# A change to a kernel

A Trainium2 kernel in raw Bass. Each change is traced through the code before it is run; then its result is given, and at the end why.

## The inputs

From the reference program:

~~~python
D_MODEL = 1024
BATCH = 1
SEQ = 256
DEPTH = 2
N_EVEN = (DEPTH + 1) // 2
N_ODD = DEPTH // 2
A_WIDTH = D_MODEL // 2
A_GROUP = 128
A_GROUPS = A_WIDTH // A_GROUP
A_CHUNK = 128
LN_EPS = 1e-5
B_WIDTH = D_MODEL // 2
B_HEAD = 64
B_HEADS = B_WIDTH // B_HEAD
LORA_W = 64
LORA_A = 64
LORA_G = 128
GN_EPS = 64e-5
SHIFT_W = 3 * B_WIDTH + LORA_W + LORA_A + LORA_G
EVEN_IN = 2 * A_WIDTH + SHIFT_W
C_HEAD = 64
C_HEADS = D_MODEL // C_HEAD
C_PATTERNS = ((128, 1), (512, 4), (2048, 16))
Q_BLOCK = 128
NEG_INF = -1e30
D_FF = 2816
CONV_WIDTH = 3
RMS_EPS = 1e-6
N_EVEN_2 = (DEPTH + 1) // 2
N_ODD_2 = DEPTH // 2
N_SUB = 3
FFN_RES = 0.5
D_FF_2 = ((8 * D_MODEL // 3 + 127) // 128) * 128
POOL_WINDOWS = (2, 4, 8, 16)
POOL_GROUPS = len(POOL_WINDOWS)
POOL_DIM = D_MODEL // 2
POOL_GROUP_DIM = POOL_DIM // POOL_GROUPS
D_SSM = D_MODEL
SSD_HEADDIM = 64
SSD_HEADS = D_SSM // SSD_HEADDIM
SSD_GROUPS = 2
D_STATE = 128
CONV_K = 4
CONV_DIM = D_SSM + 2 * SSD_GROUPS * D_STATE
def setup_inputs(seed=0):
    out = dict(first_inputs(seed))
    for name, value in second_inputs(seed + 1).items():
        if name != "x":
            out[name + "_2"] = value
    for name, value in third_inputs(seed + 2).items():
        if name != "x":
            out[name + "_3"] = value
    return out
def setup_inputs(seed=0):
    import zlib
    import numpy as np
    out = dict(_drawn_inputs(seed))
    spreads = {}
    factors = {'ev_ln_g': 5.213,
     'ev_ln_b': 4.75,
     'ev_b_s': 3.521,
     'ev_w2': 6.523,
     'ev_a0': 2.914,
     'ev_k_k': 8.0,
     'ev_k_a': 6.025,
     'ev_gn_g': 6.441,
     'ev_gn_b': 5.47,
     'od_norm': 8.0,
     'pool_scale_2': 5.388,
     'ssd_conv_b_2': 6.823,
     'ssd_d_2': 6.97,
     'ssd_norm_g_2': 3.486,
     'mla_q_norm_g_2': 8.0,
     'mla_kv_norm_g_2': 7.605,
     'gla_out_norm_3': 3.205,
     'conv_b_3': 4.033}
    for name, (base, spread) in spreads.items():
        noise = np.random.default_rng([zlib.crc32(name.encode()), seed]).standard_normal(out[name].shape)
        drawn = base * np.exp(spread * noise) if base else spread * noise
        out[name] = jnp.asarray(drawn.astype(out[name].dtype))
    for name, factor in factors.items():
        out[name] = (out[name] * factor).astype(out[name].dtype)
    return out
~~~

## The kernel

This version passes the check below. Parts that the changes do not touch are left out, as marked.

~~~python
from contextlib import ExitStack
import numpy as np
import concourse.bass as bass
from concourse import mybir
F32 = mybir.dt.float32
F32R = mybir.dt.float32r
I32 = mybir.dt.int32
ALU = mybir.AluOpType
ACT = mybir.ActivationFunctionType
P = 128
T = 256
NCH = T // P
D = 1024
KD = D // P
# ... lines 15 to 19 left out
HALF_E = float(np.exp(-0.5))
STREAM = [
    ("ev_in", "A", 11), ("ev_out", "B", 4), ("ffn0", "F", 33),
    ("qkv", "A", 12), ("od_out", "B", 4), ("ffn1", "F", 33),
    ("ffn2", "F", 33), ("ab_in", "A", 13), ("ab_out", "B", 6), ("ffn3", "F", 33),
# ... lines 25 to 31 stand in the diff
    BASE[_n] = UNITS
    UNITS += _c
VECS = [
    ("ev_norm", 8), ("ev_ln_g", 4), ("ev_ln_b", 4), ("ev_mu", 14), ("ev_a0", 4), ("ev_k_k", 4), ("ev_k_a", 4),
    ("ev_r_k", 4), ("ev_gn_g", 4), ("ev_gn_b", 4), ("ff_norm0", 8), ("ff_norm1", 8), ("od_norm", 8),
    ("final_norm", 8),
    ("norm_g_2", 48), ("mod_b_2", 144), ("pool_scale_2", 4), ("ssd_conv_w_2", 48), ("ssd_conv_b_2", 12),
    ("ssd_d_2", 8), ("ssd_norm_g_2", 8), ("mla_q_norm_g_2", 6), ("mla_kv_norm_g_2", 2), ("final_norm_g_2", 8),
# ... lines 40 to 49 left out
CONSTS = [("tri", 256), ("ident", 128), ("ones", 128), ("blk64", 128), ("eps", 4)]
CCOL = {}
_v = 0
for _n, _c in CONSTS:
# ... lines 54 to 60 stand in the diff
    c[:, 0:128], c[:, 128:256] = s <= t, s < t
    c[:, CCOL["ident"]:CCOL["ident"] + P] = np.eye(P)
    c[:, CCOL["ones"]:CCOL["ones"] + P] = 1
    c[:, CCOL["blk64"]:CCOL["blk64"] + P] = (s // 64) == (t // 64)
    for e, j in EPS_COL.items():
        c[:, CCOL["eps"] + j] = e
# ... lines 67 to 75 left out
    bias = np.where(many > 0, np.log(np.maximum(many, 1)) * 8.0, -1e30)
    out["dil"] = np.concatenate([bias[:P, :P], bias[P:]], 1)
    bias = np.where(d >= 0, 0.0, -1e30)
# ... lines 79 to 88 left out
    out["ssd"] = np.concatenate([np.tile(cnt, (P, 1)), sel.reshape(P, -1)], 1)
# ... lines 90 to 99 left out
class Steps:
# ... lines 101 to 107 left out
    def at(self, name):
        return self.known[name] if self.known is not None else 1
def three_blocks(nc, dram, out, counts):
    S = Steps(counts)
    stack = ExitStack()
    with stack:
        def sb(name, shape, dt=F32):
            return stack.enter_context(nc.sbuf_tensor(name, shape, dt))
        def sem(name):
            return stack.enter_context(nc.semaphore(name))
        ring = sb("ring", [P, SLOTS, UNIT])
        w_hi = sb("w_hi", [P, SLOTS, UNIT], F32R)
        w_lo = sb("w_lo", [P, SLOTS, UNIT], F32R)
        x = sb("x", [P, KD, T])
# ... lines 122 to 127 stand in the diff
        const = sb("const", [P, NCONST])
        mod = sb("mod", [P, 144])
        modg = sb("modg", [P, 48])
        modr = sb("modr", [P, 48])
        mixed_size = 21504
        below = sb("below_mix", [P, 768])
        with ExitStack() as over:
# ... lines 135 to 138 left out
            g_hi = over.enter_context(nc.sbuf_tensor("g_hi", [P, KF, T], F32R))
            g_lo = over.enter_context(nc.sbuf_tensor("g_lo", [P, KF, T], F32R))
        with ExitStack() as over:
            over.enter_context(nc.sbuf_tensor("below", [P, mixed_size - 8 * T], F32))
            e_hi = over.enter_context(nc.sbuf_tensor("e_hi", [P, 4, T], F32R))
            e_lo = over.enter_context(nc.sbuf_tensor("e_lo", [P, 4, T], F32R))
        with ExitStack() as over:
            p_hi = over.enter_context(nc.sbuf_tensor("p_hi", [P, KD, T], F32R))
            over.enter_context(nc.sbuf_tensor("below_a", [P, T], F32))
            a_hi = over.enter_context(nc.sbuf_tensor("a_hi", [P, 4, T], F32R))
            a_lo = over.enter_context(nc.sbuf_tensor("a_lo", [P, 4, T], F32R))
            over.enter_context(nc.sbuf_tensor("below_p", [P, 10752 - 17 * T], F32))
            p_lo = over.enter_context(nc.sbuf_tensor("p_lo", [P, KD, T], F32R))
        with ExitStack() as over:
            over.enter_context(nc.sbuf_tensor("below_o", [P, 9728], F32))
            o_hi = over.enter_context(nc.sbuf_tensor("o_hi", [P, KD, T], F32R))
            o_lo = over.enter_context(nc.sbuf_tensor("o_lo", [P, KD, T], F32R))
        with ExitStack() as over:
            over.enter_context(nc.sbuf_tensor("below_n", [P, 17408], F32))
# ... lines 158 to 162 left out
        ps = [stack.enter_context(nc.psum_tensor(f"ps{i}", [P, 512], F32)) for i in range(8)]
# ... lines 164 to 175 left out
        def after(name):
            return steps[name.split(":")[0]], S.at(name)
        def step(name):
            S.mark(name)
            return steps[name.split(":")[0]], 1
# ... lines 181 to 184 left out
        def V(name, j=0, n=1):
            return vec[:, VCOL[name] + j:VCOL[name] + j + n]
# ... lines 187 to 198 left out
        ones, ident, blk64, tri = C("ones"), C("ident"), C("blk64"), C("tri", 256)
        eps_at = {e: const[:, CCOL["eps"] + j:CCOL["eps"] + j + 1] for e, j in EPS_COL.items()}
# ... lines 201 to 210 left out
        def hi(act, n, i=0):
            if not isinstance(i, int) or n < UNITS:
# ... lines 213 to 215 left out
                act.activation(w_hi[:, n % SLOTS], ring[:, n % SLOTS], ACT.Copy).then_inc(hi_ready, 1)
# ... lines 217 to 233 left out
        def a_unit(pe, n, bank, i=0, blocks=2, ks=KD, parts=None, mid=None):
            pe.wait_ge(lo_ready[n % SLOTS], n // SLOTS + 1 + i)
            s = n % SLOTS
            if parts:
                for k in range(ks):
                    pe.wait_ge(*after(f"act:{parts}.hi{k}"))
                    for b in range(2):
                        c, o = (2 * k + b) * P, ps[bank][:, b * T:(b + 1) * T]
                        pe.matmul(o, w_hi[:, s, c:c + P], h_hi[:, k], start=b == 0 and k == 0, stop=False,
                                  skip_group_check=True)
                        pe.matmul(o, w_lo[:, s, c:c + P], h_hi[:, k], start=False, stop=False, skip_group_check=True)
                for k in range(ks):
                    if k % 2 == 0:
                        pe.wait_ge(*after(f"dve:{parts}.lo{k // 2}"))
                    for b in range(2):
                        c, o = (2 * k + b) * P, ps[bank][:, b * T:(b + 1) * T]
                        done = pe.matmul(o, w_hi[:, s, c:c + P], h_lo[:, k], start=False, stop=b == 1 and k == ks - 1,
                                         skip_group_check=True)
# ... lines 252 to 273 left out
        def b_unit(pe, n, i, a_hi, a_lo, first, last, tag=None, far=False, banks=(2, 3, 4, 5), mid=None):
# ... lines 275 to 280 left out
            for kk, b in tiles:
# ... lines 282 to 284 left out
                done = product(pe, down_block(b, far, banks), (w_hi[:, s, c:c + P], w_lo[:, s, c:c + P]), a_hi(kk), a_lo(kk),
                               first and kk == 0 and (b % 2 == 0 or far and b == 7), last and kk == 1 and b % 2 == 1,
                               skip_group_check=True)
# ... lines 288 to 290 left out
        def norm_act(act, tag, src, kb, size, eps, ready, shift=None, dst=0, split=True, between=None):
# ... lines 292 to 297 left out
        def square_tiles(tag, kb):
            return [(0, 2), (2, 2), (4, 2), (6, 1), (7, 1)] if tag in STAGES else [(k, 2) for k in range(0, kb, 2)]
        def norm_act_squares(act, tag, src, kb, eps, ready, dst=0):
            for q, (k, n) in enumerate(square_tiles(tag, kb)):
                for w in ready(q):
                    act.wait_ge(*w)
                act.activation(hf[:, dst + k:dst + k + n], src[:, k:k + n], ACT.Square).then_inc(*step(f"act:{tag}.sq{q}"))
                if q == 0:
# ... lines 306 to 311 stand in the diff
            for k in range(kb):
                act.wait_ge(*after(f"dve:{tag}.h{k}"))
                src, dest = hf[:, dst + k], h_hi[:, dst + k]
                done = act.activation(dest, src, ACT.Copy) if shift is None else \
                    act.activation(dest, src, ACT.Identity, bias=shift(k))
                done.then_inc(*step(f"act:{tag}.hi{k}"))
# ... lines 318 to 323 stand in the diff
                                   ALU.add).then_inc(*step(f"pool:{tag}.pair{q}"))
        def keep_warm(pe, n, bank=1):
            for _ in range(n):
                pe.matmul(ps[bank][:, 0:T], ones, tri, start=True, stop=True)
        def norm_pe(pe, tag, kb, dst=0):
            if tag not in STAGES:
                norm_pe_sums(pe, tag, kb, dst)
# ... lines 331 to 336 stand in the diff
                    done = pe.matmul(sums[:, c:c + 1], hf[:, k, c * P:(c + 1) * P], ones[:, 0:1],
                                     start=k == 0 and c == 0, stop=k == 4 and c == 1, skip_group_check=True)
                if k == 0:
                    keep_warm(pe, 1, warm)
            done.then_inc(*step(f"pe:{tag}.ss"))
# ... lines 342 to 347 stand in the diff
                if k % 2 == 0:
                    pe.wait_ge(*after(f"act:{tag}.sq{k // 2}"))
                for c in range(NCH):
                    done = pe.matmul(ps[sums][:, c:c + 1], hf[:, dst + k, c * P:(c + 1) * P], ones[:, 0:1],
                                     start=k == 0 and c == 0, stop=k == kb - 1 and c == 1, skip_group_check=True)
            done.then_inc(*step(f"pe:{tag}.ss"))
        def norm_pe_over(pe, tag):
            over = norm_banks(tag)[1]
            pe.wait_ge(*after(f"dve:{tag}.rstd"))
            for c in range(NCH):
                done = pe.matmul(ps[over][:, c * P:(c + 1) * P], rtok[:, c:c + 1].broadcast_to([P, P]), ident,
                                 start=True, stop=True)
            done.then_inc(*step(f"pe:{tag}.over"))
        def norm_dve(dve, tag, src, kb, gain, shift=None, dst=0, split=True, to=None):
            norm_dve_root(dve, tag)
# ... lines 363 to 369 stand in the diff
            for k in range(kb):
                dve.scalar_tensor_tensor(out=hf[:, dst + k] if to is None else to[:, k], in0=src[:, k],
                                         scalar=gain(k), in1=rstd_over, op0=ALU.mult,
                                         op1=ALU.mult).then_inc(*step(f"dve:{tag}.h{k}"))
            for q in range(kb // 2 if split else 0):
                dve.wait_ge(*after(f"act:{tag}.hi{2 * q + 1}"))
                k = dst + 2 * q
                if shift is None:
                    done = dve.tensor_tensor(h_lo[:, k:k + 2], hf[:, k:k + 2], h_hi[:, k:k + 2], ALU.subtract)
                else:
                    for j in range(2):
                        done = dve.scalar_tensor_tensor(out=h_lo[:, k + j], in0=hf[:, k + j], scalar=shift(k + j),
                                                        in1=h_hi[:, k + j], op0=ALU.add, op1=ALU.subtract)
# ... lines 383 to 388 stand in the diff
                far = tag.startswith("ffn")
                dve.wait_ge(*(after(f"pe:{tag}.b{q}") if q < 3 + far else (unit_done, last_unit + 1)))
                banks = DOWN_BANKS.get(tag, (2, 3, 4, 5))
                for b in range(k, k + n):
                    o = down_block(b, far, banks)
                    if factor is None and n == 1:
                        done = dve.tensor_tensor(x[:, b], o, x[:, b], ALU.add)
# ... lines 396 to 401 left out
                done.then_inc(*step(f"dve:{tag}.res{q}"))
            if between is not None:
                lo_half(dve, between, 1)
        def b_stage_pe(pe, name, waits, tag, shift=0, begin=0):
# ... lines 406 to 450 left out
        def a_stage_act(act, name, off, ch, tok=None, by_token=0, half_last=False, behind={}):
            b = BASE[name]
            def one(n, i):
                act.wait_ge(unit_done, n + 1 + i * 3)
                act.activation(mix[:, bass.ds(off + (n - b) * 512 + i * 1536, 512)], ps[(n - b) % 3][:],
                               ACT.Copy).then_inc(z_free, 1)
                hi(act, n + SLOTS, i)
            groups(act, name, 0, ch - half_last, one)
            if half_last:
                n = b + ch - 1
                act.wait_ge(unit_done, n + 1)
                act.activation(mix[:, off + (ch - 1) * 512:off + (ch - 1) * 512 + T], ps[(n - b) % 3][:, 0:T],
                               ACT.Copy).then_inc(z_free, 1)
                hi(act, n + SLOTS)
            for l in range(ch, ch + by_token):
                act.wait_ge(unit_done, b + l + 1)
                act.activation(tok(l - ch), ps[l % 3][:].rearrange("p (c n) -> p c n", c=2),
                               ACT.Copy).then_inc(z_free, 1)
# ... lines 469 to 478 left out
        FFN_TURNS = 9
# ... lines 480 to 485 left out
        def mod_dve(dve, name, j, turn, i):
# ... lines 487 to 492 left out
            if j == each - 1:
                dve.wait_ge(m_done, u + 1 + i * each)
                c, n = 2 * (u + 1 - each), 2 * each
                dve.tensor_tensor(mod[:, bass.ds(c + i * n, n)], m_sum[:, 0:n],
                                  vec[:, bass.ds(VCOL["mod_b_2"] + c + i * n, n)], ALU.add).then_inc(m_part, 1)
                dve.wait_ge(m_part, MOD_TURN[name][0] + turn + 1 + i)
        MOD_GAINS = {"ffn1": (0, (0,)), "ffn2": (0, (1, 2)), "ffn3": (1, (0,)), "ffn4": (1, (1, 2))}
        def mod_gains(dve, name):
# ... lines 501 to 508 stand in the diff
        def ffn_order(eng, name, up, down):
            b = BASE[name]
            up(0, b, 0), up(1, b + 1, 0)
# ... lines 512 to 536 left out
        def ffn_act(act, name):
            f = int(name[3:])
            conv = name in conv_ffns
            def up(m, n, i):
                e = m % 2
                act.wait_ge(unit_done, n + 1 + i * 3)
                if conv:
# ... lines 544 to 547 left out
                    for half in range(2):
                        done = act.activation(acc[:, e, half], ps[e][:, half * T:(half + 1) * T], ACT.Identity,
                                              scale=vat("fcw" + name[3:], 88 + 22 * half + m + i * 2),
                                              bias=vat("fcb" + name[3:], 22 * half + m + i * 2))
# ... lines 552 to 562 left out
                act.activation(dst, gf[:, e], ACT.Copy).then_inc(ghi_done, 1)
                if m == KF - 1:
                    hi(act, n + SLOTS)
                if m == 1 and name in ("ffn0", "ffn3"):
                    act.wait_ge(load_sem("c"), 16 if name == "ffn0" else 32)
# ... lines 568 to 572 left out
        def ffn_dve(dve, name):
            f = int(name[3:])
            conv = name in conv_ffns
            def up(m, n, i):
                e = m % 2
                if conv:
# ... lines 579 to 581 left out
                    for half in range(2):
                        dve.scalar_tensor_tensor(out=acc[:, e, half, 1:T], in0=zs[:, e, half, 0:T - 1],
                                                 scalar=vat("fcw" + name[3:], 44 + 22 * half + m + i * 2),
                                                 in1=acc[:, e, half, 1:T], op0=ALU.mult,
                                                 op1=ALU.add).then_inc(taps_done, 1)
                    for half in range(2):
                        dve.wait_ge(taps_done, k + half + 1 + i * 8)
                        dve.scalar_tensor_tensor(out=acc[:, e, half, 2:T], in0=zs[:, e, half, 0:T - 2],
                                                 scalar=vat("fcw" + name[3:], 22 * half + m + i * 2),
                                                 in1=acc[:, e, half, 2:T], op0=ALU.mult,
                                                 op1=ALU.add).then_inc(taps_done, 1)
# ... lines 593 to 603 left out
                if name in dve_alone:
                    dve.wait_ge(ghi_done, 22 * f + m + 1 + i * 2)
                    dst, src = (g_lo[:, m], g_hi[:, m]) if isinstance(i, int) else (g_lo[:, m + 2 * i], g_hi[:, m + 2 * i])
                    dve.tensor_tensor(dst, gf[:, e], src, ALU.subtract).then_inc(glo_done, 1)
                if name in MOD_FIRST and m % 2 < MOD_EACH[name]:
                    if not isinstance(i, int):
                        mod_dve(dve, name, m % 2, 1, i)
                    elif m in (2, 3):
                        if m == 2 and name in ("ffn0", "ffn3"):
                            dve.wait_ge(*after(f"act:{name}.c"))
                        mod_dve(dve, name, m % 2, 0, 0)
# ... lines 615 to 620 stand in the diff
        def ffn_pool(pool, name):
            f = int(name[3:])
            def up(m, n, i):
                pool.wait_ge(ghi_done, 22 * f + m + 1 + i * 2)
                dst, src = (g_lo[:, m], g_hi[:, m]) if isinstance(i, int) else (g_lo[:, m + 2 * i], g_hi[:, m + 2 * i])
                pool.tensor_tensor(dst, gf[:, m % 2], src, ALU.subtract).then_inc(glo_done, 1)
# ... lines 627 to 687 left out
        def ev_act_loads(act):
            s = load_sem("ev")
# ... lines 690 to 696 left out
            act.dma_start(gb_rel[32:33], dram["const"][0:1, CCOL["ones"]:CCOL["ones"] + 8]).then_inc(load_sem("rel"), 16)
            act.dma_start(ev_rows[0:1], dram["ev_rows"].rearrange("(a p) n -> a p n", a=1)).then_inc(s, 16)
        def ev_pool(pool):
            pool.wait_ge(load_sem("ev"), 96)
# ... lines 701 to 711 left out
        def ev_pe_early(pe):
            raw, pm = ev_raw, ev_pm
            for l in range(EV_UNITS):
# ... lines 715 to 719 left out
                if l == 5:
                    pe.wait_ge(*after("act:ev.sq"))
# ... lines 722 to 725 left out
                    pe.wait_ge(load_sem("ev"), 96)
# ... lines 727 to 765 left out
        def ev_pe(pe):
# ... lines 767 to 827 left out
            for h in range(0, 8, 2):
                pe.matmul(bank(7, 4, 64)[:, h // 2], ev_m4[1][:, h, 1], ev_v[:, 1, 64 * h:64 * h + 64], start=h == 0, stop=False,
                          skip_group_check=True)
# ... lines 831 to 854 left out
            for h in range(1, 8, 2):
                pe.matmul(bank(6, 4, 64)[:, h // 2], ev_m4[1][:, h, 1], ev_v[:, 1, 64 * h:64 * h + 64], start=h == 1, stop=False,
                          skip_group_check=True)
# ... lines 858 to 877 left out
            for h in range(8):
                r = ev_rows_of(h)
                pe.matmul(bank(7, 4, P)[r, h // 2], ev_z[r, h // 2], ev_ar[r, h // 2, 1, 0], start=h < 2, stop=False,
                          skip_group_check=True)
# ... lines 882 to 908 left out
        def ev_pe_corrections(pe, c, at):
            for h in range(8):
                done = pe.matmul(bank(at, 4, P)[ev_rows_of(h), h // 2], ev_u[:, h], ev_m4[c][:, h, 2], start=False, stop=h > 5,
                                 skip_group_check=True)
# ... lines 913 to 955 left out
        def ev_act_early(act):
            raw, pm = ev_raw, ev_pm
            for l in range(EV_UNITS):
# ... lines 959 to 973 left out
                if l == 5:
                    act.wait_ge(*after("pe:ev.var"))
                    act.activation(rms[:], ps[7][:, 0:T], ACT.Sqrt, scale=1.0 / 512,
                                   bias=eps_at[1e-5]).then_inc(*step("act:ev.std"))
# ... lines 978 to 989 left out
                if l == 8:
# ... lines 991 to 994 left out
                    for b in range(4):
                        done = act.activation(ev_e1[:, b].rearrange("p c e t -> p (c e t)"), ps[3 + b][:], ACT.Exp,
                                              scale=-HALF_E)
# ... lines 998 to 1008 left out
        def ev_act(act):
# ... lines 1010 to 1044 left out
            act.activation(hroot[:, 0], ps[0][:, 0:16], ACT.Sqrt, scale=1.0 / 64,
                           bias=eps_at[64e-5]).then_inc(*step("act:ev.oroot"))
# ... lines 1047 to 1050 left out
        def ev_dve_early(dve):
            raw, pm = ev_raw, ev_pm
            for l in range(EV_UNITS):
# ... lines 1054 to 1058 left out
                if 3 <= l < 10:
                    for b in ORDER[2 * l - 6:2 * l - 4]:
                        dve.wait_ge(*after(f"act:ev.p{b}"))
                        dve.scalar_tensor_tensor(out=pm[:, b, 1:T], in0=raw[:, raw_of[b], 0:T - 1], scalar=V("ev_mu", b),
                                                 in1=pm[:, b, 1:T], op0=ALU.mult, op1=ALU.add).then_inc(*step(f"dve:ev.p{b}"))
                if l == 5:
# ... lines 1065 to 1069 left out
                    dve.reciprocal(rstd[:], rms[:]).then_inc(*step("dve:ev.lrstd"))
                    dve.wait_ge(*after("dve:ev.lrstd"))
                    dve.tensor_tensor(ev_xc, ev_xc, by_block(rstd[:], 4), ALU.mult).then_inc(*step("dve:ev.v1"))
# ... lines 1073 to 1077 left out
                if l == 7:
# ... lines 1079 to 1083 left out
                    dve.tensor_tensor(pm[:, 4:8], pm[:, 4:8], hf[:, 4:8], ALU.mult).then_inc(*step("dve:ev.k"))
                if l == 8:
# ... lines 1086 to 1094 left out
                    dve.reciprocal(hroot[:, 1], hroot[:, 0]).then_inc(*step("dve:ev.krs"))
# ... lines 1096 to 1111 left out
        def ev_dve(dve):
# ... lines 1113 to 1132 left out
            for m in range(16):
# ... lines 1134 to 1139 left out
                dve.tensor_tensor(ev_m4[m // 8][:, m % 8].rearrange("p (f e) t -> p f e t", f=2),
                                  bank(6 + m % 2, 2, 2, P), tri2.unsqueeze(1).broadcast_to([P, 2, 2, P]), ALU.mult).then_inc(*step(f"dve:ev.m4_{m}"))
# ... lines 1142 to 1154 left out
            for l in range(6):
# ... lines 1156 to 1168 left out
                if l == 3:
                    for b in range(4):
                        done = dve.tensor_scalar(ev_bonus[:, b], ev_bonus[:, b], V("ev_gn_b", b), None, ALU.add)
                    done.then_inc(*step("dve:ev.shift"))
# ... lines 1173 to 1190 left out
            dve.reciprocal(hroot[:, 1], hroot[:, 0]).then_inc(*step("dve:ev.ors"))
            dve.wait_ge(*after("pe:ev.oover"))
            for j in range(2):
# ... lines 1194 to 1199 left out
                if j == 0:
                    dve.wait_ge(*after("dve:ev.shift"))
                dve.tensor_tensor(ev_oc[:, s], ev_oc[:, s], ev_bonus[:, s], ALU.add).then_inc(*step(f"dve:ev.ob{j}"))
# ... lines 1203 to 1216 left out
        norm_of = {
            "ev": (lambda k: V("ev_norm", k), None, None),
            "ffn0": (lambda k: V("ff_norm0", k), None, None),
            "dil": (lambda k: V("od_norm", k), None, None),
            "ffn1": (lambda k: V("ff_norm1", k), None, None),
            "ffn2": (gain_of(0, 0), shift_of(0, 0), factor_of(0, 0)),
            "ssd": (gain_of(0, 1), shift_of(0, 1), factor_of(0, 1)),
            "ffn3": (gain_of(0, 2), shift_of(0, 2), factor_of(0, 2)),
# ... lines 1225 to 1234 stand in the diff
        for a, b in (("ev", "ev_out"), ("dil", "od_out"), ("ssd", "ab_out"), ("mla", "mla_o"), ("gla", "mix_out")):
            if b in BASE:
                last_unit[a] = BASE[b] + count[b] - 1
        mixers = {
            "pe": {}, "act": {}, "dve": {}, "pool": {},
        }
        def source_ready(i):
# ... lines 1242 to 1248 stand in the diff
            b_stage_pe(pe, "ev_out", [None, None, "dve:ev.yblo0", "dve:ev.yblo1"], "ev", begin=2)
        def ev_all_act(act):
            ev_act_early(act)
# ... lines 1252 to 1267 left out
        def att_pe_step(pe, a, k):
            t, n = a["tag"], a["heads"] // 2
            if k < n:
# ... lines 1271 to 1274 left out
                last = len(terms[0]) - 1
# ... lines 1276 to 1307 left out
        def att_act_step(act, a, k):
# ... lines 1309 to 1327 left out
            if m >= 0 and m % 2 == 1:
                j = m // 2
                act.wait_ge(*after(f"pe:{t}.o{m}"))
                act.activation(a["to"][0][:, 2 * j:2 * j + 2], bank(6 + j % 2, 2, T), ACT.Copy).then_inc(*step(f"act:{t}.hi{j}"))
# ... lines 1332 to 1334 left out
        def att_dve_step(dve, a, k, between=None):
            t, n = a["tag"], a["heads"] // 2
            if k < n:
# ... lines 1338 to 1340 left out
                for h in (2 * k, 2 * k + 1):
                    for c in range(NCH):
                        done = dve.tensor_tensor_reduce(out=att_rows(a, h, c), in0=scores_of(a, h)[c], in1=a["bias"](h, c),
                                                        scale=1.0, scalar=-3e38, op0=ALU.add, op1=ALU.max,
# ... lines 1345 to 1352 left out
            if 0 <= m < n:
                pair = slice(2 * m, 2 * m + 2)
                dve.wait_ge(*after(f"act:{t}.e{m}"))
                dve.reciprocal(a["st"][:, 3, pair], a["st"][:, 2, pair]).then_inc(*step(f"dve:{t}.r{m}"))
# ... lines 1357 to 1366 left out
                dve.tensor_tensor(a["to"][1][:, 2 * j:2 * j + 2], bank(6 + j % 2, 2, T), a["to"][0][:, 2 * j:2 * j + 2],
                                  ALU.subtract).then_inc(*step(f"dve:{t}.lo{j}"))
# ... lines 1369 to 1378 left out
        dil = {
# ... lines 1380 to 1390 left out
        def dil_pe(pe):
# ... lines 1392 to 1409 left out
            for l in range(4):
                if l < 3:
                    att(12 + l)
                pe.wait_ge(*after(f"dve:dil.att.lo{l}"))
# ... lines 1414 to 1417 left out
        def dil_act(act):
            b = BASE["qkv"]
            act.dma_start(dl_bias, dram["c_dil"]).then_inc(load_sem("dil"), 16)
            for l, (what, j) in enumerate(DIL_ORDER):
# ... lines 1422 to 1426 left out
                else:
                    to = dl_q if what == "q" else dl_k
# ... lines 1429 to 1440 left out
                    dve.wait_ge(load_sem("dil"), 16)
# ... lines 1442 to 1456 left out
        mla = {
            "tag": "mla.att", "heads": 16, "scale": float(1 / np.sqrt(96)),
            "terms": lambda h: [(head_rows(ml_q, h), head_rows(ml_k, h)),
                                (ml_q[32 * (h % 4):32 * (h % 4) + 32, 8 + h // 4],
                                 ml_in[32 * (h % 4):32 * (h % 4) + 32, 8])],
            "v": lambda h, s: ml_v[:, s, 64 * h:64 * h + 64],
# ... lines 1463 to 1471 left out
        def mla_pe(pe):
# ... lines 1473 to 1479 left out
            def turned():
                pe.wait_ge(z_free, z + ML_R + 2)
                pe.wait_ge(load_sem("mla"), 32)
                for j in range(5):
                    src = ml_in[:, 8] if j == 4 else ml_q[:, 8 + j]
                    done = pe.matmul(bank(2 + j // 2, 2, T)[:, j % 2], ml_rot, src, start=True, stop=True)
                done.then_inc(*step("pe:mla.rot"))
            def values():
                n = b + ML_V
                for w in ("act:mla.kv.hi1", "dve:mla.kv.lo0"):
                    pe.wait_ge(*after(w))
                pe.wait_ge(lo_ready[n % SLOTS], n // SLOTS + 1)
                for c in range(NCH):
                    for half in range(2):
                        o = ps[4 + 2 * c + half][:]
                        for kk in range(2):
                            t = slice(c * P, (c + 1) * P)
                            e = kk * D + half * 512
                            wh, wl = w_hi[:, n % SLOTS, e:e + 512], w_lo[:, n % SLOTS, e:e + 512]
                            pe.matmul(o, e_hi[:, kk, t], wh, start=kk == 0, stop=False)
                            pe.matmul(o, e_lo[:, kk, t], wh, start=False, stop=False)
                            done = pe.matmul(o, e_hi[:, kk, t], wl, start=False, stop=kk == 1)
                done.then_inc(unit_done, 1)
# ... lines 1503 to 1533 left out
        def mla_act(act):
# ... lines 1535 to 1537 left out
            def squares(tag, j, dst):
                act.wait_ge(z_free, z + (1 if tag == "mla.kv" else 2 + j))
                src = ml_kv_in if tag == "mla.kv" else ml_q_in[:, 2 * j:2 * j + 2]
# ... lines 1541 to 1545 left out
            for l in range(13):
# ... lines 1547 to 1573 left out
                else:
                    j = 2 * l if l < 4 else 8 + 2 * (l - ML_R) if l < ML_N else 2 * (l - ML_N)
                    to = ml_in if l < 4 else ml_q
# ... lines 1577 to 1603 left out
            dve.wait_ge(load_sem("mla"), 32)
# ... lines 1605 to 1672 left out
            pool.wait_ge(load_sem("ssd"), 32)
# ... lines 1674 to 1762 left out
            pe.wait_ge(load_sem("ssd"), 32)
# ... lines 1764 to 1835 left out
        def ssd_act(act):
            s = load_sem("ssd")
            act.dma_start(sd_const, dram["c_ssd"]).then_inc(s, 16)
            act.dma_start(sd_pw, dram["pool_w"].rearrange("p (g n) -> p g n", g=4)).then_inc(s, 16)
            for l in range(count["ab_in"]):
# ... lines 1841 to 1862 left out
                if 0 <= l - 1 < CONV_UNITS:
                    act.wait_ge(z_free, zbase["ab_in"] + l)
                    for j, k in conv_blocks(l - 1):
                        done = act.activation(sd_cb[:, k], sd_raw[:, j], ACT.Identity, scale=V("ssd_conv_w_2", 36 + k),
                                              bias=V("ssd_conv_b_2", k))
# ... lines 1868 to 1882 left out
            for p in range(8):
# ... lines 1884 to 1886 left out
                for e in range(2):
                    for c in range(NCH):
                        done = act.activation(sd_dm[p % 2][:, e, c], bank((p + 1) % 2, 2, NCH, P)[:, e, c], ACT.Relu, scale=-1.0,
                                              bias=sd_acs[:, c, 2 * p + e:2 * p + e + 1])
# ... lines 1891 to 1907 left out
            act.activation(hroot[:, 0, 0:4], ps[1][:, 0:4], ACT.Sqrt, scale=1.0 / 512,
                           bias=eps_at[1e-6]).then_inc(*step("act:ssd.grms"))
# ... lines 1910 to 2045 left out
        def gla_pe(pe):
            g = BASE["gla_in"]
            def forget():
                pe.wait_ge(load_sem("gla"), 48)
# ... lines 2050 to 2054 left out
            def sums():
# ... lines 2056 to 2101 left out
            def over():
# ... lines 2103 to 2135 left out
        def gla_act(act):
            g = BASE["gla_in"]
            s = load_sem("gla")
# ... lines 2139 to 2143 left out
            act.dma_start(gl_bt, shifted).then_inc(load_sem("bias"), 16)
            def tok(l):
                return gl_va[:, :, T * l:T * l + T] if l < 4 else gl_vb[:, :, T * (l - 4):T * (l - 4) + T]
            def forget():
# ... lines 2148 to 2152 left out
                act.activation(gl_tmp, gl_tmp, ACT.Exp, scale=-1.0).then_inc(*step("act:gla.exp"))
                act.wait_ge(*after("act:gla.exp"))
                act.activation(gl_tmp, gl_tmp, ACT.Ln, bias=1.0).then_inc(*step("act:gla.ln"))
            def decays():
# ... lines 2157 to 2160 left out
                act.activation(gl_f, ps[4][:, 0:4], ACT.Exp, scale=-1 / 16).then_inc(*step("act:gla.e"))
            def inner():
                act.wait_ge(*after("pe:gla.kT"))
                act.activation(gl_kt, bank(5, 4, P), ACT.Copy).then_inc(*step("act:gla.kT"))
# ... lines 2165 to 2173 left out
            def squares():
                act.activation(root[:, 2:3], eps_at[1e-6], ACT.Sqrt)
                for h in range(4):
                    act.wait_ge(*after(f"pe:gla.o{h}"))
                    act.activation(hf[:, 2 * h:2 * h + 2], bank(2 + h, 2, T), ACT.Square).then_inc(*step(f"act:gla.gsq{h}"))
            def rms_():
                act.wait_ge(*after("pe:gla.gss"))
                act.activation(hroot[:, 0, 0:8], ps[6][:, 0:8], ACT.Sqrt, scale=1 / 256,
                               bias=eps_at[1e-6]).then_inc(*step("act:gla.grms"))
            def high():
                for h in range(4):
                    act.wait_ge(*after(f"dve:gla.hn{h}"))
                    act.activation(p_hi[:, 2 * h:2 * h + 2], gl_r[:, 2 * h:2 * h + 2], ACT.Copy).then_inc(*step(f"act:gla.ghi{h}"))
# ... lines 2187 to 2204 left out
            for q in range(4):
                act.wait_ge(*after(f"dve:gla.mx{q}"))
                p = (2 * q + 4) % KD
                act.activation(h_hi[:, p:p + 2], gl_mixed[:, 2 * q:2 * q + 2],
                               ACT.Copy).then_inc(*step(f"act:gla.mhi{q}"))
            hi(act, BASE["br_moba"] + 1 + SLOTS)
            b_stage_act(act, "mix_out", owed=1)
        def gla_dve(dve):
# ... lines 2213 to 2218 left out
            def softplus():
                dve.wait_ge(*after("dve:gla.neg"))
                dve.wait_ge(*after("act:gla.ln"))
                dve.tensor_tensor(gl_sp, gl_sp, gl_tmp, ALU.add).then_inc(*step("dve:gla.sp"))
# ... lines 2223 to 2227 left out
            def masked():
                dve.wait_ge(*after("pe:gla.at"))
# ... lines 2230 to 2242 left out
            def roots():
                dve.wait_ge(*after("act:gla.grms"))
                dve.reciprocal(hroot[:, 1, 0:8], hroot[:, 0, 0:8]).then_inc(*step("dve:gla.grs"))
# ... lines 2246 to 2255 left out
                    s = slice(2 * h, 2 * h + 2)
                    dve.wait_ge(*after(f"act:gla.ghi{h}"))
                    dve.tensor_tensor(p_lo[:, s], gl_r[:, s], p_hi[:, s], ALU.subtract).then_inc(*step(f"dve:gla.glo{h}"))
            before = {6: negative, 7: softplus, 10: decayed, 11: masked, 14: gated, 15: roots, 16: scaled, 18: low}
# ... lines 2260 to 2265 stand in the diff
                    att_dve_step(dve, moba, l - GL_ATT)
                lo(dve, g + l + SLOTS)
            b_stage_dve(dve, "br_gla", owed=1)
# ... lines 2269 to 2278 left out
            for q in range(4):
# ... lines 2280 to 2283 left out
                dve.tensor_tensor(gl_mixed[:, s], gl_mixed[:, s], gl_gb[:, s], ALU.add).then_inc(*step(f"dve:gla.mx{q}"))
# ... lines 2285 to 2292 left out
        with nc.Block() as block:
            @block.sync
            def _(sp):
                sp.dma_start(x[:], dram["x"].rearrange("p (k t) -> p k t", k=KD)).then_inc(x_in, 16)
# ... lines 2297 to 2317 left out
                at = SLOTS
                for s in MOD_FIRST:
                    b, each = BASE[s], MOD_EACH[s]
                    if s in ("ffn0", "ffn3"):
                        units(at, b + 5)
                        at = b + 5
                        sp.wait_ge(*after("dve:ev.res4" if s == "ffn0" else "dve:ssd.res4"))
# ... lines 2325 to 2337 left out
                                sp.wait_ge(m_done, MOD_FIRST[s] + j + 1 + i * each)
                                mod_unit(s, j, 1, i)
                    at = b + 8 + 3 * (FFN_TURNS - 1)
                units(at, UNITS)
# ... lines 2342 to 2348 stand in the diff
                sp.dma_start(out, src[:].rearrange("p k t -> p (k t)")).then_inc(stored, 16)
                sp.wait_ge(stored, 16)
            @block.tensor
            def _(pe):
                pe.wait_ge(const_in, 16)
                for i, s in enumerate(STAGES):
                    norm_pe(pe, s, KD)
# ... lines 2356 to 2360 left out
            def _(act):
                act.wait_ge(const_in, 16)
                owed = None
                for i, s in enumerate(STAGES):
                    norm_act(act, s, x, KD, D, 1e-6, source_ready(i), shift=norm_of[s][1],
                             split=not s.startswith("fin"), between=(lambda: hi(act, 0)) if i == 0 else None)
# ... lines 2367 to 2376 left out
            def _(dve):
                dve.wait_ge(vec_in, 16)
                dve.tensor_scalar(omu[:], V("ev_mu", 0, 14), -1.0, 1.0, ALU.mult, ALU.add)
                dve.tensor_scalar(omka[:], V("ev_k_a", 0, 4), -1.0, 1.0, ALU.mult,
                                  ALU.add).then_inc(*step("dve:ev.omu"))
# ... lines 2382 to 2389 stand in the diff
                    if s.startswith("ffn"):
                        ffn_dve(dve, s)
                    elif s in mixers["dve"]:
                        mixers["dve"][s](dve)
                    if not s.startswith("fin"):
                        residual_dve(dve, s, last_unit[s], norm_of[s][2], between_of(s))
# ... lines 2396 to 2431 left out
def lay_out(a):
    at = {}
# ... lines 2434 to 2538 left out
~~~

## The check

Each version is built for the chip and then run in the instruction-level simulator with its race detector on. The run must end, and the outputs must be finite and agree with the reference within bounds. A version can fail by a data race, a semaphore race, a deadlock, NaN or inf, wrong values, a read of memory that it has not written, or a refusal by the build. The simulator fills memory that was never written with NaN and refuses most reads of bytes that still belong to an earlier tile.

## Change 1, to the kernel above

~~~diff
--- before.py
+++ after.py
@@ -25,7 +25,8 @@
     ("ffn4", "F", 33), ("mla_in", "A", 13), ("mla_o", "B", 4), ("ffn5", "F", 33),
     ("gla_in", "A", 27), ("br_gla", "B", 4), ("br_moba", "B", 2), ("mix_out", "B", 4), ("ffn6", "F", 33),
 ]
-STAGES = ['ev', 'ffn0', 'dil', 'ffn1', 'fin1', 'ffn2', 'ssd', 'ffn3', 'ffn4', 'mla', 'ffn5', 'fin2', 'gla', 'ffn6', 'fin3']
+STAGES = ['ev', 'ffn0', 'dil', 'ffn1', 'ffn2', 'ssd', 'ffn3', 'ffn4', 'mla', 'ffn5', 'gla', 'ffn6', 'fin3']
+TWICE = {"ffn2": "final_norm", "gla": "final_norm_g_2"}
 BASE = {}
 UNITS = 0
 for _n, _k, _c in STREAM:
@@ -54,7 +55,7 @@
     CCOL[_n] = _v
     _v += _c
 NCONST = _v
-EPS_COL = {1e-6: 0, 1e-5: 1, 64e-5: 2}
+EPS_COL = {1e-6: 0, 1e-5: 1, 64e-5: 2, 1e-12: 3}
 def shape_constants():
     s, t = np.arange(P)[:, None], np.arange(P)[None, :]
     c = np.zeros((P, NCONST), np.float32)
@@ -122,6 +123,10 @@
         hf = sb("hf", [P, KD, T])
         root = sb("root", [P, 3])
         rtok = sb("rtok", [P, 2])
+        twice_w = sb("twice_w", [P, 2, KD, 2])
+        twice_g = sb("twice_g", [P, 2, KD])
+        twice_root = sb("twice_root", [P, 4])
+        twice_rtok = sb("twice_rtok", [P, 4])
         rms = sb("rms", [P, T])
         rstd = sb("rstd", [P, T])
         vec = sb("vec", [P, NVEC])
@@ -306,6 +311,13 @@
                     act.activation(root[:, 2:3], eps_at[eps], ACT.Sqrt)
         def norm_act_root(act, tag, size, eps):
             act.wait_ge(*after(f"pe:{tag}.ss"))
+            if tag in TWICE:
+                sums = ps[norm_banks(tag)[0]]
+                act.activation(twice_root[:, 0:2], sums[:, 1:4:2], ACT.Sqrt, scale=1.0 / size,
+                               bias=eps_at[1e-12]).then_inc(*step(f"act:{tag}.rms"))
+                act.activation(twice_root[:, 2:4], sums[:, 0:4:2], ACT.Sqrt, scale=1.0 / size,
+                               bias=eps_at[eps]).then_inc(*step(f"act:{tag}.rms1"))
+                return
             act.activation(root[:, 0:2], ps[norm_banks(tag)[0]][:, 0:2], ACT.Sqrt, scale=1.0 / size,
                            bias=eps_at[eps]).then_inc(*step(f"act:{tag}.rms"))
         def norm_act_parts(act, tag, kb, shift=None, dst=0):
@@ -318,6 +330,8 @@
         def norm_banks(tag):
             return (2, 3) if tag in ("mla.kv", "mla.q") else (4, 7) if tag in ("ffn1", "ffn5") else (0, 7) if tag in STAGES else (6, 7)
         def norm_pool(pool, tag):
+            if tag in TWICE:
+                return
             for q in range(3):
                 pool.wait_ge(*after(f"act:{tag}.sq{q}"))
                 pool.tensor_tensor(hf[:, 2 * q], hf[:, 2 * q], hf[:, 2 * q + 1],
@@ -331,6 +345,9 @@
                 norm_pe_over(pe, tag)
                 return
             sums, warm = ps[norm_banks(tag)[0]], 6 if tag in ("ffn1", "ffn5") else 1
+            if tag in TWICE:
+                norm_pe_twice(pe, tag, sums, warm)
+                return
             for k, w in ((0, "pool:{}.pair0"), (2, "pool:{}.pair1"), (6, "act:{}.sq3"), (7, "act:{}.sq4"), (4, "pool:{}.pair2")):
                 pe.wait_ge(*after(w.format(tag)))
                 for c in range(NCH):
@@ -342,6 +359,27 @@
             keep_warm(pe, 1, warm)
             norm_pe_over(pe, tag)
             keep_warm(pe, 2, warm)
+        def norm_pe_twice(pe, tag, sums, warm):
+            w = list(TWICE).index(tag)
+            for q, (k0, n) in enumerate(square_tiles(tag, KD)):
+                pe.wait_ge(*after(f"act:{tag}.sq{q}"))
+                for k in range(k0, k0 + n):
+                    for c in range(NCH):
+                        done = pe.matmul(sums[:, 2 * c:2 * c + 2], hf[:, k, c * P:(c + 1) * P], twice_w[:, w, k],
+                                         start=k == 0 and c == 0, stop=k == KD - 1 and c == 1, skip_group_check=True)
+                if q == 0:
+                    keep_warm(pe, 1, warm)
+            done.then_inc(*step(f"pe:{tag}.ss"))
+            keep_warm(pe, 1, warm)
+            over = ps[norm_banks(tag)[1]]
+            for j, (made, name) in enumerate((("rstd", "over"), ("rstd1", "over1"))):
+                pe.wait_ge(*after(f"dve:{tag}.{made}"))
+                for c in range(NCH):
+                    done = pe.matmul(over[:, j * T + c * P:j * T + (c + 1) * P],
+                                     twice_rtok[:, 2 * j + c:2 * j + c + 1].broadcast_to([P, P]), ident,
+                                     start=True, stop=True)
+                done.then_inc(*step(f"pe:{tag}.{name}"))
+            keep_warm(pe, 1, warm)
         def norm_pe_sums(pe, tag, kb, dst=0):
             sums = norm_banks(tag)[0]
             for k in range(kb):
@@ -363,7 +401,29 @@
             norm_dve_parts(dve, tag, src, kb, gain, shift, dst, split, to)
         def norm_dve_root(dve, tag):
             dve.wait_ge(*after(f"act:{tag}.rms"))
+            if tag in TWICE:
+                dve.reciprocal(twice_rtok[:, 0:2], twice_root[:, 0:2]).then_inc(*step(f"dve:{tag}.rstd"))
+                dve.wait_ge(*after(f"act:{tag}.rms1"))
+                dve.reciprocal(twice_rtok[:, 2:4], twice_root[:, 2:4]).then_inc(*step(f"dve:{tag}.rstd1"))
+                return
             dve.reciprocal(rtok[:], root[:, 0:2]).then_inc(*step(f"dve:{tag}.rstd"))
+        def twice_tables(dve):
+            ones_at = twice_w[:].rearrange("p a k b -> p (a k) b")[:, :, 0]
+            dve.tensor_copy(ones_at, ones[:, 0:2 * KD])
+            for w, name in enumerate(TWICE.values()):
+                g, square = V(name, 0, KD), twice_w[:, w, :, 1]
+                dve.tensor_tensor(square, g, g, ALU.mult).then_inc(*step(f"dve:twice.sq{w}"))
+                dve.wait_ge(*after(f"dve:twice.sq{w}"))
+                dve.tensor_scalar(square, square, 1e-6, None, ALU.add)
+                done = dve.tensor_tensor(twice_g[:, w], g, (V("norm_g_2", 0, KD), V("norm_mix_3", 0, KD))[w], ALU.mult)
+            done.then_inc(*step("dve:twice.tables"))
+        def twice_scaled(dve, tag, k, n):
+            if k == 0:
+                dve.wait_ge(*after(f"pe:{tag}.over1"))
+            over1 = ps[norm_banks(tag)[1]][:, T:2 * T]
+            for b in range(k, k + n):
+                dve.scalar_tensor_tensor(out=x[:, b], in0=x[:, b], scalar=V(TWICE[tag], b), in1=over1, op0=ALU.mult,
+                                         op1=ALU.mult).then_inc(*step(f"dve:{tag}.re{b}"))
         def norm_dve_parts(dve, tag, src, kb, gain, shift=None, dst=0, split=True, to=None):
             dve.wait_ge(*after(f"pe:{tag}.over"))
             rstd_over = ps[norm_banks(tag)[1]][:, 0:T]
@@ -383,6 +443,8 @@
                 done.then_inc(*step(f"dve:{tag}.lo{q}"))
         DOWN_BANKS = {"dil": (2, 3, 0, 1), "mla": (2, 3, 0, 1)}
         def residual_dve(dve, tag, last_unit, factor=None, between=None):
+            if tag in TWICE:
+                dve.wait_ge(*after(f"dve:{tag}.re7"))
             for q, (k, n) in enumerate(square_tiles(tag, KD)):
                 if q == 1 and between is not None:
                     lo_half(dve, between, 0)
@@ -501,8 +563,10 @@
             l, parts = MOD_GAINS[name]
             for q in parts:
                 a, g = 72 * l + 24 * q, 24 * l + 8 * q
+                if g == 0:
+                    dve.wait_ge(*after("dve:twice.tables"))
                 dve.scalar_tensor_tensor(out=modg[:, g:g + 8], in0=mod[:, a + 8:a + 16], scalar=1.0,
-                                         in1=V("norm_g_2", g, 8), op0=ALU.add, op1=ALU.mult)
+                                         in1=V("norm_g_2", g, 8) if g else twice_g[:, 0], op0=ALU.add, op1=ALU.mult)
                 done = dve.tensor_scalar(modr[:, g:g + 8], mod[:, a + 16:a + 24], 1.0 if q == 1 else 0.5, None, ALU.mult)
             done.then_inc(*step(f"dve:mod.{name}"))
             dve.wait_ge(*after(f"dve:mod.{name}"))
@@ -615,6 +679,10 @@
             def down(j, n, i):
                 if name in dve_alone and j < 9:
                     lo(dve, n + SLOTS, i)
+                if j == 0 and name == "ffn0":
+                    twice_tables(dve)
+                if j == 0 and name in TWICE:
+                    twice_scaled(dve, name, 0, KD)
                 if j == 10 and name in MOD_GAINS:
                     mod_gains(dve, name)
             ffn_order(dve, name, up, down)
@@ -1225,10 +1293,8 @@
             "ffn4": (gain_of(1, 0), shift_of(1, 0), factor_of(1, 0)),
             "mla": (gain_of(1, 1), shift_of(1, 1), factor_of(1, 1)),
             "ffn5": (gain_of(1, 2), shift_of(1, 2), factor_of(1, 2)),
-            "gla": (lambda k: V("norm_mix_3", k), None, None),
+            "gla": (lambda k: twice_g[:, 1, k:k + 1], None, None),
             "ffn6": (lambda k: V("norm_ffn_3", k), None, None),
-            "fin1": (lambda k: V("final_norm", k), None, None),
-            "fin2": (lambda k: V("final_norm_g_2", k), None, None),
             "fin3": (lambda k: V("norm_final_3", k), None, None),
         }
         last_unit = dict(ffn_last)
@@ -1242,7 +1308,7 @@
             if i == 0:
                 return lambda q: [(x_in, 16), (vec_in, 16), (const_in, 16)]
             p = STAGES[i - 1]
-            return lambda q: [after(f"dve:{p}.h{(1, 3, 5, 6, 7)[q]}") if p.startswith("fin") else after(f"dve:{p}.res{q}")]
+            return lambda q: [after(f"dve:{p}.res{q}")]
         def ev_all_pe(pe):
             ev_pe_early(pe)
             ev_pe(pe)
@@ -2260,6 +2326,8 @@
             for l in range(27):
                 if l in before:
                     before[l]()
+                if 1 <= l < 5:
+                    twice_scaled(dve, "gla", 2 * l - 2, 2)
                 if l == GL_ATT:
                     dve.wait_ge(load_sem("bias"), 16)
                 if l >= GL_ATT:
@@ -2342,7 +2410,7 @@
                 last = STAGES[-1]
                 if last.startswith("fin"):
                     sp.wait_ge(*after(f"dve:{last}.h7"))
-                    src = hf if last == "fin3" else x
+                    src = hf
                 else:
                     sp.wait_ge(*after(f"dve:{last}.res4"))
                     src = x
@@ -2382,8 +2450,7 @@
                 owed = None
                 lo(dve, 0)
                 for i, s in enumerate(STAGES):
-                    norm_dve(dve, s, x, KD, norm_of[s][0], shift=norm_of[s][1], split=not s.startswith("fin"),
-                             to=x if s.startswith("fin") and s != "fin3" else None)
+                    norm_dve(dve, s, x, KD, norm_of[s][0], shift=norm_of[s][1], split=not s.startswith("fin"))
                     for n in ([1, 2] if i == 0 else [owed] if owed else []):
                         lo(dve, n)
                     owed = None if s.startswith("fin") else last_unit[s] + SLOTS
~~~

### Trace

1. The diff, in order.
   - STAGES loses fin1 and fin2; TWICE maps ffn2 and gla to a first-norm gain.
   - EPS_COL gains 1e-12 at column 3.
   - New SBUF: twice_w [P,2,8,2], twice_g [P,2,8], twice_root [P,4], twice_rtok [P,4].
   - ACT root: two Sqrt reads of the sums bank, steps rms and rms1.
   - Pool: the pair sums are skipped for TWICE.
   - PE: norm_pe_twice writes sums columns 0..3, then over (columns 0:256) and over1 (256:512) of one bank.
   - DVE: two reciprocals, twice_tables, twice_scaled (x in place, steps re0..re7), and a residual wait on re7.
   - mod_gains uses twice_g[:, 0] for g == 0.
   - Calls are added in ffn_dve down(0) and in gla_dve at l = 1..4. The norm table, source_ready, the final store source and norm_dve lose their fin1/fin2 cases.

2. Arithmetic. With r = 1/sqrt(mean(x²)+e), the middle x' is x·r·g. Then mean(x'²)+e = r²·(mean(x²(g²+e)) + e²), with e = 1e-6 and e² = 1e-12. The second normalisation of x' is therefore x·g/sqrt(mean(x²(g²+1e-6))+1e-12). The weights are `tensor_scalar(square, square, 1e-6, None, ALU.add)` and the bias is eps_at[1e-12]. The formula is right.

3. Columns. For c = 0 the PE writes sums columns 0,1 and for c = 1 columns 2,3. Column 0 of each pair is weighted by one, column 1 by g²+e. `sums[:, 1:4:2]` is {1,3} and goes to twice_root 0:2; `sums[:, 0:4:2]` is {0,2} and goes to 2:4. over uses twice_rtok[0], [1]; over1 uses [2], [3]. These agree. start is set only at k = 0, c = 0. That clears the bank's bits, so c = 1 at k = 0 overwrites and k = 1..7 accumulate.

4. The eps column. CONSTS gives "eps" four columns, and column 3 is now filled by the loop over EPS_COL. No width grows. The new SBUF is 128+64+16+16 = 224 bytes per partition, which is small; the total cannot be formed here.

5. Are the tables written before they are read? twice_tables runs in ffn0's down(0) on DVE. `ones_at` is 16 elements at stride 2 and the source is ones[:, 0:16], so the shapes match. `square` is written, its step is waited for, and 1e-6 is added. The last tensor_tensor carries `dve:twice.tables`. mod_gains("ffn1") waits for that step before reading twice_g[:, 0]. The PE first reads twice_w in ffn2, behind act:ffn2.sq0, which waits for dve:ffn1.res0, a much later DVE step. Closed. norm gain k of gla reads twice_g[:, 1, k:k+1], also long after.

6. Does down(0) run just once? The loop body in ffn_order is left out. The sync code gives `at = b + 5` before the turns and b + 8 + 3·8 = b + 32 after them, so the head holds up 0..3 and down 0 and eight turns follow. down(0) is then outside the loop.

7. The removed stages. source_ready for ffn2 now gives dve:ffn1.res{q}, q = 0..4, one per square tile: (0,2), (2,2), (4,2), (6,1), (7,1). The pool work goes, and norm_pe_twice waits for act sq0..sq4 instead, so the hf blocks it reads are plain squares. No consumer of a pool pair step is left for these tags.

8. x in place. The squares read x, and ss follows them. DVE reads x for h0..h7, then waits for `act:{tag}.hi7`, which follows h7, before twice_scaled writes x[:, b]. For gla, l = 1..4 gives k = 0,2,4,6 with n = 2, covering re0..re7. The final store uses hf for fin3. Closed.

9. Bank 0 reads. ACT reads the sums bank twice. Could the PE overwrite it with up unit 0 before the second read? The PE waits for `dve:{tag}.rstd1`, which follows rms1. Closed by that wait. keep_warm uses bank 1, not 0.

10. Bank 7. norm_banks("ffn2") is (0, 7), so both broadcasts live in ps[7], which is [P, 512] fp32, one 2 KiB bank. PE order for j = 0: wait rstd, two matmuls into columns 0:128 and 128:256, inc `pe:ffn2.over`. For j = 1: wait `dve:ffn2.rstd1`, two matmuls into 256:384 and 384:512, inc over1.
   DVE order: reciprocal (rstd), wait rms1, reciprocal (rstd1), then norm_dve_parts with `dve.wait_ge(*after(f"pe:{tag}.over"))`. Next come eight scalar_tensor_tensor reads with in1 = `ps[...][:, 0:T]`, bank 7.

11. Is anything between over1's matmuls and those reads? DVE waits for over only. The over1 wait sits in twice_scaled, reached after the h blocks. The PE waits for rstd1, which DVE signals before the h blocks, and for nothing that follows them. Neither side is ordered with the other. The columns are disjoint, but all four quadrants of one bank are shared.

12. How likely is an overlap? rstd1 needs only one small ACT Sqrt and a four-element-wide table step after rstd, while the two over matmuls run. The PE then issues the over1 matmuls directly behind over, just as DVE wakes on over and starts h0. The overlap is the normal schedule. The Trainium skill's PSUM page states that a TensorE write and a VectorE read of one bank and quadrant raise PSUM_COLLISION even on disjoint columns, without arbitration.

13. Does the older code take care of this? Before, nothing wrote bank 7 after over: the trailing keep_warm goes to bank 1 or 6. residual_dve likewise waits `q < 3 + far`: without far, blocks 6 and 7 share a bank and both wait for the last unit; with far, block 7 starts its own accumulation (`far and b == 7`). Banks are treated as the unit of ordering there, and the new pair breaks that. gla repeats it: norm_banks("gla") is also (0, 7).

14. Remaining place. twice_scaled in ffn2 reads bank 7 during down(0), while the PE runs on. Whether the far down block lies in bank 7 is in left-out lines of down_block, so nothing is concluded. The waits form no cycle: rstd1 precedes over1 on both sides, and over1 depends on no later DVE step.

15. Weighing. Values, tables, column layout and step counts hold. The fault met first is in the ffn2 norm: the over1 matmuls into bank 7 are unordered with the DVE reads of `rstd_over` in bank 7. A race detector that counts bank conflicts should stop there. The residual doubt is whether it judges by bank or by bytes, since the bytes are disjoint. The forecast is a PSUM bank conflict.

Verdict before the run: it fails with a data race (chance of passing: 24 in 100).

### Result

The version failed with a data race.

~~~text
PsumBankConflict: PSUM bank conflict (core 0): DVE READ(ps7) and the earlier PE WRITE(ps7) both use PSUM bank 7, partitions 0-31, and nothing orders them: the earlier instruction is PE instruction #5403 and engine DVE is only synchronized with PE instructions through #5401.
Prior Instruction I-4482 :  PE Matmult out=[dt.float32@ps7_set+384:[[512, 128], [1, 128]]] in=[dt.float32@const_set+256:[[644, 128], [1, 128]], dt.float32@twice_rtok_set+3:[[4, 128], [0, 128]]] start_tensor_calc=True stop_tensor_calc=True tile_size=(128, 128) tile_position=(0, 0)  update:S[pe_steps]++1
Current Instruction I-15582 : DVE TensorScalarPtr wait:S[pe_steps]>=141 out=[dt.float32@hf_set:[[2048, 128], [1, 256]]] in=[dt.float32@x_set:[[2048, 128], [1, 256]], dt.float32@modg_set:[[48, 128], [1, 1]], dt.float32@ps7_set:[[512, 128], [1, 256]]] op0=AluOpType.mult reverse0=False op1=AluOpType.mult reverse1=False apply_transpose=False is_tensor_scalar_addr=False is_scalar_tensor_tensor=True is_tensor_tensor_scan=False negate_second_output=False  update:S[dve_steps]++1
~~~

## Trying a fix

Step 11 found this. The message's PE instruction #5403 writes ps7 at column 384 from twice_rtok column 3, the last over1 matmul of ffn2. The DVE read of ps7 columns 0:256 with modg waits only for `over`, #5401. The reads in norm_dve_parts must wait for over1, in gla too.

~~~diff
--- before.py
+++ after.py
@@ -426,5 +426,5 @@
                                          op1=ALU.mult).then_inc(*step(f"dve:{tag}.re{b}"))
         def norm_dve_parts(dve, tag, src, kb, gain, shift=None, dst=0, split=True, to=None):
-            dve.wait_ge(*after(f"pe:{tag}.over"))
+            dve.wait_ge(*after(f"pe:{tag}.over1" if tag in TWICE else f"pe:{tag}.over"))
             rstd_over = ps[norm_banks(tag)[1]][:, 0:T]
             for k in range(kb):
~~~

over1 is the last write of either broadcast, so waiting for it orders both halves of ps7 before h0. Its only needs are rstd and rstd1, which DVE signals earlier in its queue, so no cycle and no count changes. The remaining risk is twice_scaled in ffn2, which reads ps7 during down(0): if the left-out down_block puts block 7 there, a conflict that this one hid appears. A pass is more likely than not. Chance of passing: 70 in 100.

The patched version passed the check.

The pass confirms that waiting for `over1` orders both halves of bank 7 before the reads, and the feared `down_block` conflict did not appear; that fear rested on a left-out line. The patched version was not run on a chip. The patch cures the fault in `ffn2` and, through the same line, in `gla`. It leaves the wait in `twice_scaled` redundant.

## Why change 1 failed

The deciding rule is the Trainium skill's, from its PSUM page: a TensorE write that overlaps a VectorE read in one bank and quadrant raises `PSUM_COLLISION`, disjoint columns included, and mostly returns wrong read data. Before the change the one broadcast was the norm's only write to bank 7, and `over` covered it. On a chip the failing version would risk that error and wrong values whenever the two accesses overlap in time; this was not run on a chip.

The trace in hindsight. The forecast was right. Steps 10 and 11 decided it. Step 12 has a false detail, "a four-element-wide table step": the DVE work is `dve.reciprocal(twice_rtok[:, 2:4], twice_root[:, 2:4])`, two columns and no table. Its "normal schedule" is an estimate of timing; the message shows only that order is missing. The doubt in step 15 is settled: for this pair, a PE write and a DVE read in one PSUM bank, the detector judges by bank and partitions, not by bytes. Step 6 infers the loop head from `at = b + 5`, with the body of `ffn_order` left out. Step 14's open place remains in the patched version, where `twice_scaled` still reads bank 7 during `down(0)`; the passing run reported no conflict there.

To carry over. When a second PE result is placed in unused columns of a PSUM bank, check that every other engine's read or write in the same bank and quadrants, the reads of the first result included, is ordered against the second write, since disjoint columns of one bank and quadrant still conflict.
